# A change to a kernel

A Trainium2 kernel in raw Bass. Each change is traced through the code before it is run; then its result is given, and at the end why.

## The inputs

From the reference program:

~~~python
D_MODEL = 1024
BATCH = 1
SEQ = 1024
DEPTH = 1
DEC_BATCH = 8
DEC_SEQ = 16
PAST_LEN = 512
CHUNK = 64
N_META = 16
HEAD_DIM = 64
FOX_HEADS = 8
SWA_HEADS = 8
SWA_KV_HEADS = 2
WINDOW = 128
WINDOW_CHUNKS = WINDOW // CHUNK
SWA_BUF = min(WINDOW, PAST_LEN)
D_FF = 4 * D_MODEL
ROPE_THETA = 10000.0
Q_BLOCK = 128
EPS = 1e-6
FORGET_BIAS_INIT = 3.0
FOX_W = FOX_HEADS * HEAD_DIM
SWA_QW = SWA_HEADS * HEAD_DIM
SWA_KVW = SWA_KV_HEADS * HEAD_DIM
IN_SIZES = (FOX_W, FOX_W, FOX_W, FOX_HEADS, SWA_QW, SWA_KVW, SWA_KVW, D_MODEL, D_MODEL)
D_IN = sum(IN_SIZES)
kernel_name = "fox_swa_sink_meta_streaming_encoder_step"
_drawn_inputs = setup_inputs
def setup_inputs(seed: int = 0) -> dict:
    key = jax.random.key(seed)
    ks = jax.random.split(key, 20)
    nrm = lambda k, shape, scale: jax.random.normal(k, shape, jnp.float32) * scale
    return {
        'x_prompt': nrm(ks[0], (BATCH, SEQ, D_MODEL), 1.0),
        'x_sample': nrm(ks[1], (DEC_BATCH, DEC_SEQ, D_MODEL), 1.0),
        'cache_fox_k': nrm(ks[2], (DEPTH, DEC_BATCH, PAST_LEN, FOX_HEADS, HEAD_DIM), 1.0),
        'cache_fox_v': nrm(ks[3], (DEPTH, DEC_BATCH, PAST_LEN, FOX_HEADS, HEAD_DIM), 1.0),
        'cache_fox_logf': jax.nn.log_sigmoid(FORGET_BIAS_INIT + nrm(ks[4], (DEPTH, DEC_BATCH, PAST_LEN, FOX_HEADS), 1.0)),
        'cache_swa_k': nrm(ks[5], (DEPTH, DEC_BATCH, SWA_BUF, SWA_KV_HEADS, HEAD_DIM), 1.0),
        'cache_swa_v': nrm(ks[6], (DEPTH, DEC_BATCH, SWA_BUF, SWA_KV_HEADS, HEAD_DIM), 1.0),
        'meta_tokens': nrm(ks[7], (N_META, D_MODEL), 1.0),
        'w_in': nrm(ks[8], (DEPTH, D_MODEL, D_IN), D_MODEL ** -0.5),
        'b_forget': FORGET_BIAS_INIT + nrm(ks[9], (DEPTH, FOX_HEADS), 0.1),
        'attn_sinks': nrm(ks[10], (DEPTH, SWA_HEADS), 0.5),
        'w_o_fox': nrm(ks[11], (DEPTH, FOX_W, D_MODEL), FOX_W ** -0.5),
        'w_o_swa': nrm(ks[12], (DEPTH, SWA_QW, D_MODEL), SWA_QW ** -0.5),
        'w_out': nrm(ks[13], (DEPTH, D_MODEL, D_MODEL), D_MODEL ** -0.5),
        'g_pre_mix': 1.0 + nrm(ks[14], (DEPTH, D_MODEL), 0.05),
        'g_post_mix': 1.0 + nrm(ks[15], (DEPTH, D_MODEL), 0.05),
        'g_pre_mlp': 1.0 + nrm(ks[16], (DEPTH, D_MODEL), 0.05),
        'g_post_mlp': 1.0 + nrm(ks[17], (DEPTH, D_MODEL), 0.05),
        'w_up': nrm(ks[18], (DEPTH, D_MODEL, D_FF), D_MODEL ** -0.5),
        'w_down': nrm(ks[19], (DEPTH, D_FF, D_MODEL), D_FF ** -0.5),
    }
def setup_inputs(seed=0):
    import zlib
    import numpy as np
    out = dict(_drawn_inputs(seed))
    spreads = {}
    factors = {'attn_sinks': 8.0}
    for name, (base, spread) in spreads.items():
        noise = np.random.default_rng([zlib.crc32(name.encode()), seed]).standard_normal(out[name].shape)
        drawn = base * np.exp(spread * noise) if base else spread * noise
        out[name] = __import__('jax').numpy.asarray(drawn.astype(out[name].dtype))
    for name, factor in factors.items():
        out[name] = (out[name] * factor).astype(out[name].dtype)
    return out
~~~

## The kernel

This version passes the check below. Parts that the changes do not touch are left out, as marked.

~~~python
from contextlib import ExitStack
import concourse.bass as bass
from concourse import mybir
P = 128
F32 = mybir.dt.float32
F32R = mybir.dt.float32r
ALU = mybir.AluOpType
ACT = mybir.ActivationFunctionType
AX_X = mybir.AxisListType.X
D = 1024
KT = D // P
META, SEQ, STREAMS, NEW = 16, 1024, 8, 16
PAST, SBUF_WIN = 512, 128
SAMPLE = STREAMS * NEW
TOK = SEQ + SAMPLE
NT = META + TOK
KEYS = META + SEQ
S0 = KEYS
HEADS, DH = 8, 64
# ... lines 20 to 41 left out
ITEMS = 64
GROUPS = ITEMS // 2
STEPS = ITEMS + 3
KVB = [P * j for j in range(9)] + [KEYS]
def u_q(p):
    return 3 * p + 1
# ... lines 48 to 55 left out
def fox_w(i):
    return META + P * (i + 1)
# ... lines 58 to 80 left out
TURN, V_ROUND, K_ROUND, HI = {}, {}, {}, {}
# ... lines 82 to 102 left out
SWA_PRE, HI_PRE = number_rounds()
SWA_RB = SWA_PRE + 4
# ... lines 105 to 110 left out
        self.slot = b % 2
        self.nth = b // 2 + (per // 2) * it if per else b // 2
def layer(nc, I, O, scratch):
    o_scr, sig_scr, h_scr = scratch
    keep = ExitStack()
    with keep:
        def sb(name, shape, dt=F32, ctx=keep):
            return ctx.enter_context(nc.sbuf_tensor(name, shape, dt))
        def sem(name):
            return keep.enter_context(nc.semaphore(name))
        gb = [keep.enter_context(nc.psum_tensor(f"gb{c}", [P, 512], F32)) for c in range(3)]
        sc = [keep.enter_context(nc.psum_tensor(f"sc{c}", [P, 512], F32)) for c in range(2)]
        tp = [keep.enter_context(nc.psum_tensor(f"tp{c}", [P, 512], F32)) for c in range(2)]
        po = keep.enter_context(nc.psum_tensor("po", [P, 512], F32))
# ... lines 125 to 129 left out
        ident = sb("ident", [P, P])
# ... lines 131 to 136 left out
        mx, nm, ssum, rinv = small[:, 0:12], small[:, 12:16], small[:, 16:20], small[:, 20:24]
# ... lines 138 to 165 left out
        A2 = ExitStack()
        nA = [None, sb("nA1", [P, NT], ctx=A2)]
        kk = [sb(f"kk{s}", [P, KEYS], F32R, A2) for s in range(2)]
        qs = [sb(f"qs{s}", [P, 1024], F32R, A2) for s in range(2)]
        A0 = ExitStack()
        lz, le, lw_, ll, ld = (sb(f"lf{c}", [8, NT], ctx=A0) for c in range(5))
        lone, cum_lf = sb("lone", [8, KEYS], ctx=A0), sb("cum_lf", [8, KEYS], ctx=A0)
        A0.close()
# ... lines 174 to 180 stand in the diff
        nB = sb("nB", [P, NT], ctx=A2)
        nC = sb("nC", [P, NT], ctx=A2)
        oT = osT_rl[:, 0:SEQ]
        sh = u[0][:, 512:912]
        A2.close()
        A3 = ExitStack()
        kc, vc, kw, vw = ([None, None] for _ in range(4))
        qz = sb("qz", [P, 640], ctx=A3)
        qzs = sb("qzs", [P, P], ctx=A3)
        kc[1], vc[1] = sb("kc1", [P, 4 * 512], ctx=A3), sb("vc1", [P, 4 * 512], ctx=A3)
        kw[1], vw[1] = sb("kw1", [P, P], ctx=A3), sb("vw1", [P, P], ctx=A3)
        KcT = sb("KcT", [P, 4 * 512], ctx=A3)
        KwT = sb("KwT", [P, P], ctx=A3)
        kvn = sb("kvn", [P, 10 * NEW], ctx=A3)
        vn = sb("vn", [NEW, 5 * P], ctx=A3)
        Ps = sb("Ps", [P, 5 * P], ctx=A3)
        Pw = sb("Pw", [P, 272], ctx=A3)
        PTs = sb("PTs", [P, 8 * P], ctx=A3)
# ... lines 199 to 205 stand in the diff
        A3.close()
        A2k.close()
        A.close()
# ... lines 209 to 247 left out
        raw_full = [sem(f"raw_full{s}") for s in range(2)]
        w_hi, w_lo = sem("w_hi"), sem("w_lo")
        gemm_done = sem("gemm_done")
        bank_free = [sem(f"bank_free{c}") for c in range(3)]
        tp_full = sem("tp_full")
        tp_free = [sem(f"tp_free{s}") for s in range(2)]
        tp_hi = sem("tp_hi")
        sc_full, sc_free = sem("sc_full"), sem("sc_free")
        cst_in, cst_r, id_in, gpre_in = sem("cst_in"), sem("cst_r"), sem("id_in"), sem("gpre_in")
        x_in = [sem(f"x_in{t}") for t in range(10)]
        g_in, ssq_done, rstd_done, x_chain = sem("g_in"), sem("ssq_done"), sem("rstd_done"), sem("x_chain")
        sq_done, xs_done, x_hi, x_lo = sem("sq_done"), sem("xs_done"), sem("x_hi"), sem("x_lo")
        lf_chain, lf_act, lf_done, cum_out = sem("lf_chain"), sem("lf_act"), sem("lf_done"), sem("cum_out")
        ckb_in = [sem(f"ckb_in{h}") for h in range(2)]
        zero_s, one_set, tail_zero = sem("zero_s"), sem("one_set"), sem("tail_zero")
# ... lines 263 to 269 stand in the diff
        sig_done, sig_out = sem("sig_done"), sem("sig_out")
        rope_sh, rope_a, rope_b = sem("rope_sh"), sem("rope_a"), sem("rope_b")
        vb_kept, qb_kept, kb_out = sem("vb_kept"), sem("qb_kept"), sem("kb_out")
        c_in = [sem(f"c_in{e}") for e in range(2)]
        sam_free, s_stage, s_cs, s_red = sem("sam_free"), sem("s_stage"), sem("s_cs"), sem("s_red")
        s_exp, s_sum, s_scl = sem("s_exp"), sem("s_sum"), sem("s_scl")
        sg_in = [sem(f"sg_in{e}") for e in range(2)]
        o_hi, o_lo, m_sum, m_hi, m_lo = sem("o_hi"), sem("o_lo"), sem("m_sum"), sem("m_hi"), sem("m_lo")
        wo_hi, wo_lo = sem("wo_hi"), [sem(f"wo_lo{e}") for e in range(2)]
        g2_in, g3_in, rv_done = sem("g2_in"), sem("g3_in"), sem("rv_done")
        xr_in = [sem(f"xr_in{e}") for e in range(2)]
        dn_full, dn_free = sem("dn_full"), sem("dn_free")
        hT_full, hT_free, h_hi = sem("hT_full"), [sem(f"hT_free{e}") for e in range(2)], sem("h_hi")
        h_done, hn_done, sq_a, sq_b = sem("h_done"), sem("hn_done"), sem("sq_a"), sem("sq_b")
        h_out = [sem(f"h_out{e}") for e in range(2)]
        u_hi, u_sq, u_lo, d_hi, d_lo = sem("u_hi"), sem("u_sq"), sem("u_lo"), sem("d_hi"), sem("d_lo")
        yn_done, y_done, y_out = sem("yn_done"), [sem(f"y_done{e}") for e in range(2)], sem("y_out")
        def cols_of(w, c0, reg=None, step=0):
            v = w.rearrange("(k p) n -> p k n", p=P)
            cs_ = bass.ds(reg * step + c0, P) if step else slice(c0, c0 + P)
# ... lines 290 to 302 left out
        def hi(act, U, used=None):
# ... lines 304 to 306 left out
            nc.scalar.activation(wh[U.slot][:, :], raw[U.slot][:, :], ACT.Copy).then_inc(w_hi, 1)
        def lo(pool, U):
            pool.wait_ge(w_hi, U.n + 1)
            nc.gpsimd.tensor_tensor(wl[U.slot][:, :], raw[U.slot][:, :], wh[U.slot][:, :].bitcast(F32),
                                    ALU.subtract).then_inc(w_lo, 1)
        def gemm(pe, U, c, cols, between=()):
# ... lines 313 to 333 left out
        def four(bank):
            return bank[:, :].rearrange("p (j n) -> p j n", j=4)
        XROWS = [META] + [P] * 9
        XCOL = [0] + [META + P * t for t in range(9)]
        XSRC = [I["meta_tokens"]] + [I["x_prompt"][0, P * t:P * t + P, :] for t in range(8)] + [
            I["x_sample"].rearrange("b l d -> (b l) d")]
        def norm_sp(sp):
            sp.dma_start(ident[:, :], I["cst"][:, C_ID:C_ID + P]).then_inc(id_in, 16)
# ... lines 342 to 357 left out
        def norm_act(act):
# ... lines 359 to 372 left out
            for t in range(10):
                for later_ in between.get(t, ()):
                    square(later_)
                n, c0 = XROWS[t], XCOL[t]
                for h in range(2):
                    act.wait_ge(tp_full, 2 * t + h + 1)
                    nc.scalar.activation(Xh3[:, 4 * h:4 * h + 4, c0:c0 + n], four(tp[h])[:, :, 0:n],
                                         ACT.Copy).then_inc(x_hi, 1)
# ... lines 381 to 398 left out
        def norm_dve(v):
# ... lines 400 to 402 left out
            for t in range(11):
# ... lines 404 to 415 left out
                if t >= 1:
                    s, n, c0 = t - 1, XROWS[t - 1], XCOL[t - 1]
# ... lines 418 to 444 left out
        class Count:
            def __init__(self, b, per=0, it=0):
                self.slot = b % 2
                self.n = b + per * it if per else b
                self.half = b // 2 + (per // 2) * it if per else b // 2
        def later(base, d):
            return Count(base[0] + d, base[1], base[2])
        def positive(x):
            return not isinstance(x, int) or x > 0
        def round_fill(pe, R, blocks, n=P, m=P):
            if positive(R.half):
                pe.wait_ge(tp_free[R.slot], R.half)
            for j, src in enumerate(blocks):
                last = nc.tensor.transpose(four(tp[R.slot])[0:n, j, 0:m], src, ident[0:m, 0:m])
            last.then_inc(tp_full, 1)
# ... lines 460 to 470 left out
        def part(t, reg, size, c0=0):
# ... lines 472 to 553 left out
        def unit_kept(eng, m):
            for c in range(3):
                eng.wait_ge(bank_free[c], m + 1)
        def q_keep(act, m, c, p):
            a, b = CHUNK_ALL[c]
            if c == 0 and p >= 2:
                act.wait_ge(q_kept, p - 1)
                act.wait_ge(q_lo, 8 * (p - 1))
            gemm_wait(act, Unit(m), c)
            nc.scalar.activation(nA[p % 2][:, a:b], gb[c][:, 0:b - a], ACT.Copy, scale=-SCALE).then_inc(bank_free[c], 1)
        def k_keep(v, m, c, p):
            a, b = CHUNK_ALL[c]
            if c == 0 and p >= 1:
                v.wait_ge(k_kept, p)
                v.wait_ge(k_hi, 2 * p)
                v.wait_ge(tp_full, K_ROUND[p - 1][-1] + 1)
            gemm_wait(v, Unit(m), c)
            nc.vector.tensor_copy(nB[:, a:b], gb[c][:, 0:b - a]).then_inc(bank_free[c], 1)
        def v_keep(v, m, c, p):
            a, b = CHUNK_ALL[c]
            if c == 0 and p >= 1:
                v.wait_ge(v_kept, p)
                v.wait_ge(tp_full, V_ROUND[p - 1][-1] + 1)
            gemm_wait(v, Unit(m), c)
            nc.vector.tensor_copy(nC[:, a:b], gb[c][:, 0:b - a]).then_inc(bank_free[c], 1)
        def vb_keep(v, c):
            a, b = CHUNK_ALL[c]
            if c == 0:
                v.wait_ge(q_kept, 4)
                v.wait_ge(q_hi, 32)
            gemm_wait(v, Unit(U_VB), c)
            nc.vector.tensor_copy(nA[1][:, a:b], gb[c][:, 0:b - a]).then_inc(bank_free[c], 1)
        def gate_act(act, U, c, g):
# ... lines 587 to 589 left out
            nc.scalar.activation(sig[:, 384 * c:384 * c + 384], gb[c][:, 0:384], ACT.Tanh,
                                 scale=0.5).then_inc(bank_free[c], 1)
# ... lines 592 to 599 left out
        def rope_act(act, U, c, m, scale):
            a, b = CHUNK_ALL[c]
            gemm_wait(act, U, c)
            if positive(m):
                act.wait_ge(rope_b, m)
            for h in range(4):
                o = h ^ 1
                nc.scalar.activation(sh[32 * h:32 * h + 32, 0:b - a], gb[c][32 * o:32 * o + 32, 0:b - a],
                                     ACT.Copy, scale=scale).then_inc(rope_sh, 1)
        def rope_dve(v, U, c, m, scale, dst):
            a, b = CHUNK_ALL[c]
            v.wait_ge(rope_sh, m * 4 + 4)
            nc.vector.scalar_tensor_tensor(dst[:, a:b], gb[c][:, 0:b - a], scale, nB[:, a:b],
                                           ALU.mult, ALU.mult).then_inc(bank_free[c], 1)
        def rope_pool(pool, U, c, m, dst):
            a, b = CHUNK_ALL[c]
            pool.wait_ge(rope_sh, m * 4 + 4)
            nc.gpsimd.tensor_tensor(sh[:, 0:b - a], sh[:, 0:b - a], nC[:, a:b], ALU.mult).then_inc(rope_a, 1)
# ... lines 618 to 638 stand in the diff
                act.wait_ge(sc_full, FOX_CH[8 * H - 8])
            unit_kept(act, u_k(H // 2))
            nc.scalar.activation(kk[H % 2][hp, :], nB[hp, 0:KEYS], ACT.Copy).then_inc(k_hi, 1)
        def k_split_dve(v, H):
            hp = slice(DH * (H % 2), DH * (H % 2) + DH)
            lp = slice(DH - DH * (H % 2), P - DH * (H % 2))
            v.wait_ge(k_hi, H + 1)
            nc.vector.tensor_tensor(kk[H % 2][lp, :], nB[hp, 0:KEYS], kk[H % 2][hp, :].bitcast(F32),
                                    ALU.subtract).then_inc(k_lo, 1)
# ... lines 648 to 654 left out
        def fox_scores_pe(pe, n):
            H, i = fox_at(n)
            w, M = fox_w(i), n // 4
            if n % 4 == 0:
                pe.wait_ge(q_lo, 2 * M + 2)
# ... lines 660 to 671 left out
        def fox_max_dve(v, n):
            H, i = fox_at(n)
            us, ms, parts = u[n % 2], 3 * (n % 4), fox_chunks(i)
            if n >= 2:
                v.wait_ge(tp_full, TURN[n - 2][-1] + 1)
            if i == 0:
                v.wait_ge(ckb_in[H % 2], 16 * (H // 2) + 16)
            for j, (a, b) in enumerate(parts):
                C = Count(FOX_CH[n] + j)
# ... lines 681 to 684 left out
                nc.vector.tensor_tensor_reduce(us[:, a:b], sc[C.slot][:, 0:b - a], ckb[H % 2][:, a:b], 1.0, least,
                                               ALU.add, ALU.min, mx[:, ms + j:ms + j + 1]).then_inc(sc_free, 1)
        def fox_exp_act(act, n):
            us, m = u[n % 2][:, 0:fox_w(n % 8)], 3 * (n % 4) + len(fox_chunks(n % 8)) - 1
            act.wait_ge(sc_free, FOX_CH[n + 1])
            nc.scalar.activation(us, us, ACT.Exp, bias=mx[:, m:m + 1], scale=-1.0,
                                 accum_out=ssum[:, n % 4:n % 4 + 1]).then_inc(p_done, 1)
# ... lines 692 to 705 stand in the diff
                pool.wait_ge(tp_full, TURN[n - 2][-1] + 1)
# ... lines 707 to 716 stand in the diff
            if n == 0 and j == 0:
                act.wait_ge(cum_out, 16)
            if n % 2 == 0 and j == 0 and n >= 2:
                act.wait_ge(pv_done, n // 2)
            R = Count(TURN[n][j])
            act.wait_ge(tp_full, R.n + 1)
            nc.scalar.activation(PTh3[:, a:b, x:x + P], four(tp[R.slot])[:, 0:b - a, :], ACT.Copy).then_inc(tp_hi, 1)
        def fox_turned_dve(v, n, j):
            a, b = four_by_four(n % 8 + 2)[j]
            x = P * (n % 2)
            R = Count(TURN[n][j])
            v.wait_ge(tp_hi, HI[R.n])
            nc.vector.tensor_tensor(PTl3[:, a:b, x:x + P], four(tp[R.slot])[:, 0:b - a, :],
                                    PTh3[:, a:b, x:x + P].bitcast(F32), ALU.subtract).then_inc(tp_free[R.slot], 1)
        def fox_values_pe(pe, G):
            H, e = G // 4, G % 4
            rounds_read(pe, [Count(r) for n in (2 * G, 2 * G + 1) for r in TURN[n]])
            if G % 8 == 0:
                rounds_read(pe, [Count(r) for r in V_ROUND[G // 8]])
            if G >= 2:
                pe.wait_ge(o_done, G - 1)
            o = 2 * P * (G % 2)
# ... lines 739 to 744 left out
        def half_act(act, G, done):
            o = 2 * P * (G % 2)
            act.wait_ge(pv_done, G + 1)
            act.wait_ge(o_done, done)
            nc.scalar.activation(tmp[0:DH, :], po[DH:P, o:o + 2 * P], ACT.Copy).then_inc(o_half, 1)
        def fox_out_dve(v, G):
# ... lines 751 to 754 left out
            v.wait_ge(o_half, G + 1)
            nc.vector.tensor_tensor(oT[DH * (H % 2):DH * (H % 2) + DH, 2 * P * e:2 * P * e + 2 * P], po[0:DH, o:o + 2 * P],
                                    tmp[0:DH, :], ALU.add).then_inc(o_done, 1)
        def fox_store_o(sp, H):
            sp.wait_ge(o_done, 4 * H + 4)
# ... lines 760 to 768 left out
        def v_round_act(act, p, r):
# ... lines 770 to 773 left out
            act.wait_ge(tp_full, R.n + 1)
            nc.scalar.activation(Vs4[:, :, 4 * r:b, 0:DH], heads_of(tp[R.slot], 0, b - 4 * r), ACT.Copy).then_inc(tp_hi, 1)
            w = P * len(KVB[4 * r:4 * r + 4])
            nc.scalar.activation(tm[:, 512 * r:512 * r + w], tp[R.slot][:, 0:w], ACT.Copy).then_inc(tp_hi, 1)
        def v_round_dve(v, p, r):
            R, b = Count(V_ROUND[p][r]), min(4 * r + 4, 9)
            v.wait_ge(tp_hi, HI[R.n])
            nc.vector.tensor_tensor(Vs4[:, :, 4 * r:b, DH:P], heads_of(tp[R.slot], 0, b - 4 * r),
                                    Vs4[:, :, 4 * r:b, 0:DH].bitcast(F32), ALU.subtract).then_inc(tp_free[R.slot], 1)
        def k_round_act(act, p, r):
# ... lines 784 to 786 left out
            act.wait_ge(tp_full, R.n + 1)
            w = P * len(KVB[4 * r:4 * r + 4])
            nc.scalar.activation(tm[:, 512 * r:512 * r + w], tp[R.slot][:, 0:w], ACT.Copy).then_inc(tp_free[R.slot], 1)
        def kv_store(sp, p, rounds, p_out, s_out):
# ... lines 791 to 793 left out
            sp.dma_start(part(O[p_out][SEQ:KEYS, :], p, P), tm[0:META, SEQ:SEQ + P]).then_inc(kv_out, 16)
            sp.dma_start(part(O[s_out], p, P), tm[:, 9 * P:10 * P]).then_inc(kv_out, 16)
        def fox_pe(pe):
            for s in range(STEPS):
# ... lines 798 to 802 left out
                if 0 <= n < ITEMS:
                    for j in range(len(TURN[n])):
# ... lines 805 to 808 left out
                if s < ITEMS:
# ... lines 810 to 820 left out
                    k_round_pe(pe, p, t - 5)
                fill_pe(pe, FOX_FILL, FOX_FILL_UNITS, s, at_, fill)
        def fox_act(act):
# ... lines 824 to 829 stand in the diff
                    for j in range(len(TURN[n])):
                        fox_turned_act(act, n, j)
                if s < ITEMS:
                    fox_exp_act(act, s)
                if p < 4 and t in (2, 3):
                    for r in ((0, 1) if t == 2 else (2,)):
# ... lines 836 to 843 stand in the diff
                    if m in GATES:
                        gate_act(act, Unit(m), c, GATES.index(m))
                    elif m == U_KB:
                        rope_act(act, Unit(m), c, c, 1.0)
                    elif m in (u_q(1), u_q(2), u_q(3)):
# ... lines 849 to 851 left out
        def fox_dve(v):
            for s in range(STEPS):
                p, t = divmod(s, 16)
# ... lines 855 to 870 stand in the diff
                    fox_out_dve(v, s // 2 - 2)
                for m, c in FOX_ENDS[s]:
                    if m == U_KB:
# ... lines 874 to 877 left out
                    elif m in (u_v(1), u_v(2), u_v(3)):
                        v_keep(v, m, c, (m - 1) // 3)
                    elif m in (u_k(1), u_k(2), u_k(3)):
                        k_keep(v, m, c, (m - 1) // 3)
        def fox_keep_pool(pool, p, m, sem_, dst, src, sign):
            unit_kept(pool, m)
            nc.gpsimd.tensor_scalar(part(dst, p, P), src[:, S0:S0 + P], sign, None, ALU.mult).then_inc(sem_, 1)
        def fox_pool(pool):
            pool.wait_ge(lf_done, 1)
            for s in range(STEPS):
                p, t = divmod(s, 16)
                if s < ITEMS:
# ... lines 890 to 903 left out
        def fox_sp(sp):
            for s in range(STEPS):
# ... lines 906 to 919 left out
                if s == 58:
                    sp.wait_ge(tp_full, K_ROUND[3][-1] + 1)
# ... lines 922 to 928 left out
        def pre_round_pe(pe, j):
# ... lines 930 to 932 left out
            if j == 2:
                pe.wait_ge(rope_b, 3)
            if j < 3:
                src = [nA[1][:, c:c + P] for c in vb_blocks] + [kbT[:, S0 - P:S0], kbT[:, S0:S0 + P]]
                round_fill(pe, R, src[4 * j:4 * j + 4])
                return
            pe.wait_ge(tp_free[R.slot], R.half)
            for n, c0 in enumerate(KVB):
                last = nc.tensor.transpose(tp[R.slot][:, 8 * n:8 * n + 8], lfq[:, c0:c0 + P], ident[0:8, 0:8])
            last.then_inc(tp_full, 1)
# ... lines 943 to 947 left out
        def pre_act(act):
            act.wait_ge(rope_b, 3)
            for g in range(2):
                gp = slice(DH * g, DH * g + DH)
                nc.scalar.activation(kk[g][gp, :], kbT[gp, 0:KEYS], ACT.Copy).then_inc(k_hi, 1)
            hi(act, Unit(U_VB + 2))
            act.wait_ge(pv_done, GROUPS)
            for c in range(3):
                rope_act(act, Unit(U_QB0), c, 3 + c, -SCALE)
                if c < 2:
# ... lines 958 to 964 stand in the diff
            nc.scalar.activation(lfT[:, :], tp[R.slot][:, 0:80], ACT.Copy).then_inc(tp_free[R.slot], 1)
        def pre_round_act(act, j):
            R = Count(SWA_PRE + j)
            act.wait_ge(tp_full, R.n + 1)
            if j == 0:
                nc.scalar.activation(Vs4[0:META, :, 0:1, 0:DH], heads_of(tp[R.slot], 0, 1)[0:META], ACT.Copy).then_inc(tp_hi, 1)
            a, b = (1, 4) if j == 0 else (0, 4) if j == 1 else (0, 1)
            nc.scalar.activation(Vs4[:, :, 4 * j + a:4 * j + b, 0:DH], heads_of(tp[R.slot], a, b), ACT.Copy).then_inc(tp_hi, 1)
            nc.scalar.activation(vball[:, 512 * j:512 * j + 512], tp[R.slot][:, :], ACT.Copy).then_inc(tp_hi, 1)
        def pre_dve(v):
            for c in range(3):
                vb_keep(v, c)
            for g in range(2):
                gp, lp = slice(DH * g, DH * g + DH), slice(DH - DH * g, P - DH * g)
                v.wait_ge(k_hi, 8 + g + 1)
                nc.vector.tensor_tensor(kk[g][lp, :], kbT[gp, 0:KEYS], kk[g][gp, :].bitcast(F32),
                                        ALU.subtract).then_inc(k_lo, 1)
            for c in range(3):
                rope_dve(v, Unit(U_QB0), c, 3 + c, -SCALE, nA[0])
                if c < 2:
# ... lines 985 to 991 stand in the diff
            if j == 0:
                nc.vector.tensor_tensor(Vs4[0:META, :, 0:1, DH:P], heads_of(tp[R.slot], 0, 1)[0:META],
                                        Vs4[0:META, :, 0:1, 0:DH].bitcast(F32), ALU.subtract).then_inc(vs_done, 1)
            a, b = (1, 4) if j == 0 else (0, 4) if j == 1 else (0, 1)
            nc.vector.tensor_tensor(Vs4[:, :, 4 * j + a:4 * j + b, DH:P], heads_of(tp[R.slot], a, b),
                                    Vs4[:, :, 4 * j + a:4 * j + b, 0:DH].bitcast(F32), ALU.subtract).then_inc(tp_free[R.slot], 1)
        def pre_pool(pool):
            lo(pool, Unit(U_VB + 2))
            unit_kept(pool, U_VB)
            nc.gpsimd.tensor_copy(vbs[:, :], nA[1][:, S0:S0 + P]).then_inc(vb_kept, 1)
            for c in range(3):
                rope_pool(pool, Unit(U_QB0), c, 3 + c, nA[0])
            lo(pool, Unit(U_QB0 + 2))
        def pre_sp(sp):
            load(sp, Unit(U_VB + 4), parts_of(U_VB + 4))
            for j in range(4):
                round_read(sp, Count(SWA_PRE + j))
# ... lines 1009 to 1012 left out
            sp.dma_start(O["fox_f_p"][SEQ:KEYS, :], lfT[0:META, 64:72]).then_inc(kb_out, 16)
            sp.dma_start(O["fox_f_s"], lfT[:, 72:80]).then_inc(kb_out, 16)
# ... lines 1015 to 1046 stand in the diff
            for a, b, c in ((0, META + P, 0),) if i == 0 else ((0, META, 0), (META, META + 2 * P, s0)):
                nc.tensor.matmul(bank[:, a:b], qs[M % 2][:, qc:qc + P], kk[g][:, c:c + b - a], start=True, stop=False)
                last = nc.tensor.matmul(bank[:, a:b], qs[M % 2][:, 512 + qc:512 + qc + P], kk[g][:, c:c + b - a],
                                        start=False, stop=True)
            last.then_inc(sc_full, 1)
        def swa_max_dve(v, n):
            u_, i, h = swa_at(n)
            b, bias = (META + P, T_BAND0) if i == 0 else (META + 2 * P, T_BAND)
            C, ms = Count(SWA_CB + n), 3 * (n % 4)
            if n >= 2:
                v.wait_ge(tp_full, SWA_RB + n - 1)
            v.wait_ge(sc_full, C.n + 1)
            nc.vector.tensor_tensor_reduce(u[n % 2][:, 0:b], sc[C.slot][:, 0:b], cst[:, bias:bias + b], 1.0,
                                           nsink[:, 2 * u_ + h:2 * u_ + h + 1], ALU.add, ALU.min,
                                           mx[:, ms:ms + 1]).then_inc(sc_free, 1)
# ... lines 1062 to 1069 stand in the diff
            us, m = u[n % 2][:, 0:META + P + 1 if i == 0 else META + 2 * P + 1], 3 * (n % 4)
            act.wait_ge(sc_free, SWA_CB + n + 1)
            act.wait_ge(sink_set, n + 1)
            nc.scalar.activation(us, us, ACT.Exp, bias=mx[:, m:m + 1], scale=-1.0,
                                 accum_out=ssum[:, n % 4:n % 4 + 1]).then_inc(p_done, 1)
# ... lines 1075 to 1082 stand in the diff
        def swa_turned_act(act, n):
            a, b, x = swa_place(n)
            R = Count(SWA_RB + n)
            if n % 2 == 0 and n >= 4:
                act.wait_ge(pv_done, GROUPS + n // 2 - 1)
            act.wait_ge(tp_full, R.n + 1)
            nc.scalar.activation(PTh3[:, a:b, x:x + P], four(tp[R.slot])[:, 0:b - a, :], ACT.Copy).then_inc(tp_hi, 1)
        def swa_turned_dve(v, n):
            a, b, x = swa_place(n)
            R = Count(SWA_RB + n)
            v.wait_ge(tp_hi, HI_SWA + n + 1)
            nc.vector.tensor_tensor(PTl3[:, a:b, x:x + P], four(tp[R.slot])[:, 0:b - a, :],
                                    PTh3[:, a:b, x:x + P].bitcast(F32), ALU.subtract).then_inc(tp_free[R.slot], 1)
        def swa_values_pe(pe, G):
            u_, i = G // 8, G % 8
            rounds_read(pe, [Count(SWA_RB + 2 * G), Count(SWA_RB + 2 * G + 1)])
            if G == 0:
                pe.wait_ge(vs_done, 1)
                rounds_read(pe, [Count(SWA_PRE + 1), Count(SWA_PRE + 2)])
            pe.wait_ge(o_done, GROUPS + max(2 * G - 2, 0))
            o, b0 = 2 * P * (G % 2), 3 * (G % 2)
            for t, (k, blk) in enumerate(((META, 0), (P, 1)) if i == 0 else ((META, 0), (P, i), (P, i + 1))):
                vs = Vs4[0:k, u_ // 2, blk, :]
                nc.tensor.matmul(po[:, o:o + 2 * P], vs, PTh3[0:k, b0 + t, :], start=(t == 0), stop=False)
                last = nc.tensor.matmul(po[:, o:o + 2 * P], vs, PTl3[0:k, b0 + t, :], start=False, stop=(t == (1 if i == 0 else 2)))
            last.then_inc(pv_done, 1)
        def swa_out_dve(v, G):
            u_, i = G // 8, G % 8
            o = 2 * P * (G % 2)
            if G == 0:
                v.wait_ge(o_out[0], 16 * 4)
                v.wait_ge(o_out[1], 16 * 4)
            elif i % 4 == 0:
                v.wait_ge(o_out[i // 4], 16 * (4 + u_))
            v.wait_ge(o_half, GROUPS + G + 1)
            for h in range(2):
                nc.vector.tensor_tensor(oT[DH * h:DH * h + DH, P * i:P * i + P], po[0:DH, o + P * h:o + P * h + P],
                                        tmp[0:DH, P * h:P * h + P], ALU.add).then_inc(o_done, 1)
        def swa_store_o(sp, u_, x):
            sp.wait_ge(o_done, GROUPS + 16 * u_ + 8 * x + 8)
            sp.dma_start(o_scr[FOX_W + P * u_:FOX_W + P * u_ + P, 512 * x:512 * x + 512],
# ... lines 1124 to 1146 stand in the diff
                    else:
                        u_ = (m - 17) // 2
# ... lines 1149 to 1166 stand in the diff
                        if c == 0 and u_ == 1:
                            v.wait_ge(vb_kept, 1)
# ... lines 1169 to 1174 stand in the diff
                g, r = (2 * u_ + h) // 4, (2 * u_ + h) % 4
                nc.vector.tensor_scalar(qbs[DH * g:DH * g + DH, P * r:P * r + P], nA[u_ % 2][DH * h:DH * h + DH, S0:S0 + P],
# ... lines 1177 to 1184 stand in the diff
                        rope_pool(pool, Unit(m), c, 3 + 3 * u_ + c, nA[u_ % 2])
                    if c == 2:
# ... lines 1187 to 1194 stand in the diff
                            gate_store(sp, Unit(m), GATES.index(m))
                        if m <= 24:
                            load(sp, Unit(m + 4), parts_of(m + 4))
                if s == 58:
                    sp.wait_ge(rope_b, 15)
                    sp.wait_ge(q_lo, 32 + 4 * 15 + 4)
                    sp.wait_ge(qb_kept, 8)
                    sam_caches(sp, Sam(0, 0))
            swa_store_o(sp, 3, 1)
# ... lines 1204 to 1243 left out
        def sam_pool(pool, it):
            for e in range(2):
# ... lines 1246 to 1255 left out
                for h in range(2):
                    hp = slice(DH * h, DH * h + DH)
# ... lines 1258 to 1261 left out
                    nc.gpsimd.tensor_copy(qz3[hp, :, NEW * h:NEW * h + NEW], b_cols(qTs[hp, :], 4, S.b)).then_inc(s_stage, 1)
                    nc.gpsimd.tensor_copy(qzs4[hp, :, h, :], b_cols(qbs[hp, :], 4, S.b)).then_inc(s_stage, 1)
# ... lines 1264 to 1271 left out
        def sam_rest_pe(pe, S, following):
                e, U = S.e, S.U
                def turn_f():
                    R = S.round(5)
                    pe.wait_ge(tp_free[R.slot], R.half)
                    for t in range(4):
                        last = nc.tensor.transpose(tp[R.slot][0:8, P * t:P * t + P], clf[:, 32 * e + 8 * t:32 * e + 8 * t + 8], ident[:, :])
                    last.then_inc(tp_full, 1)
                def turn_new(R, ks):
                    pe.wait_ge(s_stage, S.b * 8 + 8)
                    pe.wait_ge(tp_free[R.slot], R.half)
                    for t, k in enumerate(ks):
                        last = nc.tensor.transpose(tp[R.slot][0:NEW, P * t:P * t + P], kvn[:, NEW * k:NEW * k + NEW], ident[:, :])
                    last.then_inc(tp_full, 1)
# ... lines 1286 to 1348 left out
        def sam_rest_dve(v, S, following):
# ... lines 1350 to 1384 left out
            for h in range(2):
                hp = slice(DH * h, DH * h + DH)
# ... lines 1387 to 1417 left out
        def sg_load(sp, s, f, reg=None):
# ... lines 1419 to 1489 left out
        def mix_tile_dve(v, M, between=None):
# ... lines 1491 to 1631 left out
        def early(g, j, down):
# ... lines 1633 to 1703 left out
        def mlp_up_act(act, g, j, c):
# ... lines 1705 to 1710 left out
            us = slice(TOK * j + 384 * c, TOK * j + 384 * c + 384)
            nc.scalar.activation(Uh[:, us], rl[m % 2], ACT.Square).then_inc(u_hi, 1)
        def mlp_up_dve(v, g, j, c):
            m = 3 * j + c
            us = slice(TOK * j + 384 * c, TOK * j + 384 * c + 384)
# ... lines 1716 to 1720 left out
            nc.vector.tensor_tensor(Ul[:, us], rl2, Uh[:, us].bitcast(F32), ALU.subtract).then_inc(u_lo, 1)
        U_B = 2
        def mlp_down_pe(pe, g, t, h):
# ... lines 1724 to 1731 left out
            for j in range(GRP):
                us = slice(TOK * j + P * t, TOK * j + P * t + P)
# ... lines 1734 to 1770 left out
        def end_dve(v, t):
# ... lines 1772 to 1778 left out
            nc.vector.scalar_tensor_tensor(yt, yt, one(62), gend[:, :], ALU.mult, ALU.mult).then_inc(yn_done, 1)
# ... lines 1780 to 1831 left out
        def _(act):
            norm_act(act)
            hi(act, Unit(2))
            lf_act_(act)
# ... lines 1836 to 1842 stand in the diff
                    k_split_act(act, 0)
            fox_act(act)
            pre_act(act)
# ... lines 1846 to 1890 left out
        @block.vector
        def _(v):
            norm_dve(v)
# ... lines 1894 to 1900 stand in the diff
            for c in range(3):
                v_keep(v, 3, c, 0)
# ... lines 1903 to 2024 left out
def tables():
# ... lines 2026 to 2039 left out
    half = DH // 2
# ... lines 2041 to 2060 left out
    arrays, I = {}, {}
# ... lines 2062 to 2064 left out
        I[name] = nc.dram_tensor(f"in_{name}", a.shape, F32, kind="ExternalInput").ap()
    for name in ("w_in", "w_o_fox", "w_o_swa", "w_out", "w_up", "w_down"):
        I[name] = I[name].rearrange("o k n -> (o k) n")
# ... lines 2068 to 2077 left out
~~~

## The check

Each version is built for the chip and then run in the instruction-level simulator with its race detector on. The run must end, and the outputs must be finite and agree with the reference within bounds. A version can fail by a data race, a semaphore race, a deadlock, NaN or inf, wrong values, a read of memory that it has not written, or a refusal by the build. The simulator fills memory that was never written with NaN and refuses most reads of bytes that still belong to an earlier tile.

## Change 1, to the kernel above

~~~diff
--- before.py
+++ after.py
@@ -174,7 +174,6 @@
         Vs = sb("Vs", [P, 18 * P], F32R, A2)
         u = [sb(f"u{s}", [P, 9 * P], ctx=A2) for s in range(2)]
         tmp = sb("tmp", [P, 2 * P], ctx=A2)
-        dg = [sb(f"dg{s}", [P, P], ctx=A2) for s in range(2)]
         PTh = sb("PTh", [P, 18 * P], F32R, A2)
         PTl = sb("PTl", [P, 18 * P], F32R, A2)
         nA[0] = sb("nA0", [P, NT], ctx=A2)
@@ -199,7 +198,7 @@
         one8 = sb("one8", [8, 512], ctx=A3)
         lf16 = sb("lf16", [8, NEW], ctx=A3)
         cs = sb("cs", [8, 528], ctx=A3)
-        sb("before_first_caches", [P, 3328], ctx=A3)
+        sb("before_first_caches", [P, 3072], ctx=A3)
         clf = sb("clf", [P, 2 * 32], ctx=A3)
         kw[0], vw[0] = sb("kw0", [P, P], ctx=A3), sb("vw0", [P, P], ctx=A3)
         kc[0], vc[0] = sb("kc0", [P, 4 * 512], ctx=A3), sb("vc0", [P, 4 * 512], ctx=A3)
@@ -263,7 +262,7 @@
         q_kept, k_kept, v_kept = sem("q_kept"), sem("k_kept"), sem("v_kept")
         q_hi, q_lo, k_hi, k_lo, vs_done = sem("q_hi"), sem("q_lo"), sem("k_hi"), sem("k_lo"), sem("vs_done")
         kv_out, tab_in = sem("kv_out"), sem("tab_in")
-        p_done, sum_inv, dg_done = sem("p_done"), sem("sum_inv"), sem("dg_done")
+        p_done, sum_inv, p_scaled = sem("p_done"), sem("sum_inv"), sem("p_scaled")
         pv_done, o_half, o_done = sem("pv_done"), sem("o_half"), sem("o_done")
         o_out = [sem(f"o_out{x}") for x in range(2)]
         sink_set = sem("sink_set")
@@ -618,21 +617,22 @@
             pool.wait_ge(rope_a, m + 1)
             pool.wait_ge(bank_free[c], U.n + 1)
             nc.gpsimd.tensor_tensor(dst[:, a:b], dst[:, a:b], sh[:, 0:b - a], ALU.add).then_inc(rope_b, 1)
-        def q_split_act(act, M):
+        def q_split_act(act, M, y):
             p, h, c0 = M // 4, M % 4 // 2, META + 512 * (M % 2)
-            if M >= 2:
+            if M >= 2 and y == 0:
                 act.wait_ge(sc_full, FOX_CH[4 * M - 4])
-            unit_kept(act, u_q(p))
-            for x in (0, DH):
-                nc.scalar.activation(qs[M % 2][x:x + DH, 0:512], nA[p % 2][DH * h:DH * h + DH, c0:c0 + 512],
-                                     ACT.Copy).then_inc(q_hi, 1)
-        def q_split_dve(v, M):
+            if y == 0:
+                unit_kept(act, u_q(p))
+            x = DH * (h ^ y)
+            nc.scalar.activation(qs[M % 2][x:x + DH, 0:512], nA[p % 2][DH * h:DH * h + DH, c0:c0 + 512],
+                                 ACT.Copy).then_inc(q_hi, 1)
+        def q_split_dve(v, M, y):
             p, h, c0 = M // 4, M % 4 // 2, META + 512 * (M % 2)
             hp = slice(DH * h, DH * h + DH)
-            v.wait_ge(q_hi, 2 * M + 2)
-            for x in (0, DH):
-                nc.vector.tensor_tensor(qs[M % 2][x:x + DH, 512:1024], nA[p % 2][hp, c0:c0 + 512],
-                                        qs[M % 2][hp, 0:512].bitcast(F32), ALU.subtract).then_inc(q_lo, 1)
+            x = DH * (h ^ y)
+            v.wait_ge(q_hi, 2 * M + 1 + y)
+            nc.vector.tensor_tensor(qs[M % 2][x:x + DH, 512:1024], nA[p % 2][hp, c0:c0 + 512],
+                                    qs[M % 2][hp, 0:512].bitcast(F32), ALU.subtract).then_inc(q_lo, 1)
         def k_split_act(act, H):
             hp = slice(DH * (H % 2), DH * (H % 2) + DH)
             if H >= 2:
@@ -692,14 +692,10 @@
         def inv_dve(v, n):
             v.wait_ge(p_done, n + 1)
             nc.vector.reciprocal(rinv[:, n % 4:n % 4 + 1], ssum[:, n % 4:n % 4 + 1]).then_inc(sum_inv, 1)
-            v.wait_ge(sum_inv, n + 1)
-            nc.vector.tensor_scalar(dg[n % 2][:, :], ident[:, :], rinv[:, n % 4:n % 4 + 1], None, ALU.mult).then_inc(dg_done, 1)
-        def turn_pe(pe, R, n, cols):
-            if positive(R.half):
-                pe.wait_ge(tp_free[R.slot], R.half)
-            for j, c in enumerate(cols):
-                last = nc.tensor.matmul(four(tp[R.slot])[:, j, :], u[n % 2][:, c:c + P], dg[n % 2][:, :], start=True, stop=True)
-            last.then_inc(tp_full, 1)
+        def scale_act(act, n, w):
+            us = u[n % 2][:, 0:w]
+            act.wait_ge(sum_inv, n + 1)
+            nc.scalar.activation(us, us, ACT.Copy, scale=rinv[:, n % 4:n % 4 + 1]).then_inc(p_scaled, 1)
         def fox_tail_pool(pool, n):
             i = n % 8
             if n >= 2:
@@ -707,10 +703,10 @@
             nc.gpsimd.memset(u[n % 2][:, fox_w(i):P * (i + 2)], 0.0).then_inc(tail_zero, 1)
         def fox_turn_pe(pe, n, j):
             if j == 0:
-                pe.wait_ge(dg_done, n + 1)
+                pe.wait_ge(p_scaled, n + 1)
                 pe.wait_ge(tail_zero, n + 1)
             a, b = four_by_four(n % 8 + 2)[j]
-            turn_pe(pe, Count(TURN[n][j]), n, [P * m for m in range(a, b)])
+            round_fill(pe, Count(TURN[n][j]), [u[n % 2][:, P * m:P * m + P] for m in range(a, b)])
         def fox_turned_act(act, n, j):
             a, b = four_by_four(n % 8 + 2)[j]
             x = P * (n % 2)
@@ -824,6 +820,8 @@
             for s in range(STEPS):
                 p, t = divmod(s, 16)
                 n = s - 2
+                if 0 <= s - 1 < ITEMS:
+                    scale_act(act, s - 1, fox_w((s - 1) % 8))
                 if s >= 4 and s % 2 == 0:
                     half_act(act, s // 2 - 2, s // 2 - 2)
                 if 0 <= n < ITEMS:
@@ -836,8 +834,8 @@
                         v_round_act(act, p, r)
                 if p < 4 and t in (5, 6, 7):
                     k_round_act(act, p, t - 5)
-                if s % 4 == 1 and (s + 3) // 4 < 16:
-                    q_split_act(act, (s + 3) // 4)
+                if s % 4 in (1, 2) and (s + 3) // 4 < 16:
+                    q_split_act(act, (s + 3) // 4, s % 4 - 1)
                 if s % 8 == 4 and (s + 4) // 8 < 8:
                     k_split_act(act, (s + 4) // 8)
                 for m, c in FOX_ENDS[s]:
@@ -855,16 +853,19 @@
                 n = s - 2
                 if 0 <= s - 1 < ITEMS:
                     inv_dve(v, s - 1)
-                if 0 <= n < ITEMS:
-                    for j in range(len(TURN[n])):
-                        fox_turned_dve(v, n, j)
+                early = 1 if 0 <= n < ITEMS and len(TURN[n]) == 3 else 0
+                if early:
+                    fox_turned_dve(v, n, 0)
                 if s < ITEMS:
                     fox_max_dve(v, s)
+                if 0 <= n < ITEMS:
+                    for j in range(early, len(TURN[n])):
+                        fox_turned_dve(v, n, j)
                 if p < 4 and t in (2, 3):
                     for r in ((0, 1) if t == 2 else (2,)):
                         v_round_dve(v, p, r)
-                if s % 4 == 2 and (s + 2) // 4 < 16:
-                    q_split_dve(v, (s + 2) // 4)
+                if s % 4 in (2, 3) and (s + 2) // 4 < 16:
+                    q_split_dve(v, (s + 2) // 4, s % 4 - 2)
                 if s % 8 == 5 and (s + 3) // 8 < 8:
                     k_split_dve(v, (s + 3) // 8)
                 if s >= 4 and s % 2 == 0:
@@ -958,7 +959,8 @@
                     for j in ((0, 1), (2,))[c]:
                         pre_round_act(act, j)
                 if c == 1:
-                    qb_split_act(act, 0)
+                    for y in range(4):
+                        qb_split_act(act, 0, y)
             hi(act, Unit(U_QB0 + 2))
             R = Count(SWA_PRE + 3)
             act.wait_ge(tp_full, R.n + 1)
@@ -985,7 +987,8 @@
                     for j in ((0, 1), (2,))[c]:
                         pre_round_dve(v, j)
                 if c == 1:
-                    qb_split_dve(v, 0)
+                    for y in range(4):
+                        qb_split_dve(v, 0, y)
         def pre_round_dve(v, j):
             R = Count(SWA_PRE + j)
             v.wait_ge(tp_hi, HI_PRE + (3, 5, 7)[j])
@@ -1015,32 +1018,30 @@
             load(sp, Unit(U_QB0 + 4), parts_of(U_QB0 + 4))
         def swa_at(n):
             return n // 16, n % 16 // 2, n % 2
-        def qb_split_act(act, M):
-            u_, c0 = M // 4, META + 2 * P * (M % 4)
-            if M >= 2:
+        def qb_split_act(act, M, y):
+            u_, c0, h = M // 4, META + 2 * P * (M % 4), y // 2
+            if M >= 2 and y == 0:
                 act.wait_ge(sc_full, SWA_CB + 4 * M - 4)
-            act.wait_ge(rope_b, 3 + 3 * u_ + (0, 1, 1, 2)[M % 4] + 1)
-            for h in range(2):
-                for x in (0, DH):
-                    nc.scalar.activation(qs[M % 2][x:x + DH, 2 * P * h:2 * P * h + 2 * P],
-                                         nA[u_ % 2][DH * h:DH * h + DH, c0:c0 + 2 * P], ACT.Copy).then_inc(q_hi, 1)
-        def qb_split_dve(v, M):
-            u_, c0 = M // 4, META + 2 * P * (M % 4)
-            v.wait_ge(q_hi, 32 + 4 * M + 4)
-            for h in range(2):
-                hp = slice(DH * h, DH * h + DH)
-                for x in (0, DH):
-                    nc.vector.tensor_tensor(qs[M % 2][x:x + DH, 512 + 2 * P * h:512 + 2 * P * h + 2 * P],
-                                            nA[u_ % 2][hp, c0:c0 + 2 * P],
-                                            qs[M % 2][hp, 2 * P * h:2 * P * h + 2 * P].bitcast(F32),
-                                            ALU.subtract).then_inc(q_lo, 1)
+            if y == 0:
+                act.wait_ge(rope_b, 3 + 3 * u_ + (0, 1, 1, 2)[M % 4] + 1)
+            x = DH * (h ^ (y % 2))
+            nc.scalar.activation(qs[M % 2][x:x + DH, 2 * P * h:2 * P * h + 2 * P],
+                                 nA[u_ % 2][DH * h:DH * h + DH, c0:c0 + 2 * P], ACT.Copy).then_inc(q_hi, 1)
+        def qb_split_dve(v, M, y):
+            u_, c0, h = M // 4, META + 2 * P * (M % 4), y // 2
+            hp = slice(DH * h, DH * h + DH)
+            x = DH * (h ^ (y % 2))
+            v.wait_ge(q_hi, 32 + 4 * M + y + 1)
+            nc.vector.tensor_tensor(qs[M % 2][x:x + DH, 512 + 2 * P * h:512 + 2 * P * h + 2 * P],
+                                    nA[u_ % 2][hp, c0:c0 + 2 * P], qs[M % 2][hp, 2 * P * h:2 * P * h + 2 * P].bitcast(F32),
+                                    ALU.subtract).then_inc(q_lo, 1)
         def swa_scores_pe(pe, n):
             u_, i, h = swa_at(n)
             g, M = u_ // 2, n // 4
             if n == 0:
                 pe.wait_ge(k_lo, 10)
-            if n % 4 == 0:
-                pe.wait_ge(q_lo, 32 + 4 * M + 4)
+            if n % 4 < 2:
+                pe.wait_ge(q_lo, 32 + 4 * M + 2 + 2 * h)
             bank = chunk_slot(pe, Count(SWA_CB + n))
             qc = 2 * P * h + P * (i % 2)
             s0 = META + P * (i - 1)
@@ -1062,8 +1063,10 @@
         def swa_sink_pool(pool, n):
             u_, i, h = swa_at(n)
             b = META + P if i == 0 else META + 2 * P
-            if n >= 2:
+            if n >= 2 and i == 0:
                 pool.wait_ge(tp_full, SWA_RB + n - 1)
+            elif n >= 2:
+                pool.wait_ge(p_done, ITEMS + n - 1)
             nc.gpsimd.tensor_copy(u[n % 2][:, b:b + 1], nsink[:, 2 * u_ + h:2 * u_ + h + 1]).then_inc(sink_set, 1)
         def swa_exp_act(act, n):
             u_, i, h = swa_at(n)
@@ -1075,8 +1078,8 @@
         def swa_slices(i):
             return (0, META) if i == 0 else (0, META, META + P)
         def swa_turn_pe(pe, n):
-            pe.wait_ge(dg_done, ITEMS + n + 1)
-            turn_pe(pe, Count(SWA_RB + n), n, swa_slices(n % 16 // 2))
+            pe.wait_ge(p_scaled, ITEMS + n + 1)
+            round_fill(pe, Count(SWA_RB + n), [u[n % 2][:, c:c + P] for c in swa_slices(n % 16 // 2)])
         def swa_place(n):
             x, b = P * (n % 2), 3 * (n // 2 % 2)
             return b, b + len(swa_slices(n % 16 // 2)), x
@@ -1124,23 +1127,26 @@
                          oT[:, 512 * x:512 * x + 512]).then_inc(o_out[x], 16)
         def swa_pe(pe):
             for s in range(STEPS):
-                if s >= 4 and s % 2 == 0:
-                    swa_values_pe(pe, s // 2 - 2)
                 if 0 <= s - 2 < ITEMS:
                     swa_turn_pe(pe, s - 2)
                 if s < ITEMS:
                     swa_scores_pe(pe, s)
+                if s >= 5 and s % 2:
+                    swa_values_pe(pe, s // 2 - 2)
                 fill_pe(pe, SWA_FILL, SWA_FILL_UNITS, s, 0, SWA_FILL[s])
+            swa_values_pe(pe, GROUPS - 1)
         def swa_act(act):
             for s in range(STEPS):
-                if s >= 4 and s % 2 == 0:
-                    half_act(act, GROUPS + s // 2 - 2, GROUPS + 2 * (s // 2 - 2))
+                if 0 <= s - 1 < ITEMS:
+                    scale_act(act, ITEMS + s - 1, META + P if (s - 1) % 16 < 2 else META + 2 * P)
                 if 0 <= s - 2 < ITEMS:
                     swa_turned_act(act, s - 2)
+                if s >= 6 and s % 2 == 0:
+                    half_act(act, GROUPS + s // 2 - 3, GROUPS + 2 * (s // 2 - 3))
                 if s < ITEMS:
                     swa_exp_act(act, s)
-                if s % 4 == 1 and (s + 3) // 4 < 16:
-                    qb_split_act(act, (s + 3) // 4)
+                if s // 4 + 1 < 16:
+                    qb_split_act(act, s // 4 + 1, s % 4)
                 for m, c in SWA_ENDS[s]:
                     if m in GATES:
                         gate_act(act, Unit(m), c, GATES.index(m))
@@ -1149,18 +1155,19 @@
                         rope_act(act, Unit(m), c, 3 + 3 * u_ + c, -SCALE)
                     if c == 2:
                         hi(act, Unit(m + 2))
+            half_act(act, 2 * GROUPS - 1, GROUPS + 2 * (GROUPS - 1))
         def swa_dve(v):
             for s in range(STEPS):
                 if 0 <= s - 1 < ITEMS:
                     inv_dve(v, ITEMS + s - 1)
+                if s < ITEMS:
+                    swa_max_dve(v, s)
                 if 0 <= s - 2 < ITEMS:
                     swa_turned_dve(v, s - 2)
-                if s < ITEMS:
-                    swa_max_dve(v, s)
-                if s % 4 == 2 and (s + 2) // 4 < 16:
-                    qb_split_dve(v, (s + 2) // 4)
-                if s >= 4 and s % 2 == 0:
-                    swa_out_dve(v, s // 2 - 2)
+                if 1 <= s and (s - 1) // 4 + 1 < 16:
+                    qb_split_dve(v, (s - 1) // 4 + 1, (s - 1) % 4)
+                if s >= 6 and s % 2 == 0:
+                    swa_out_dve(v, s // 2 - 3)
                 for m, c in SWA_ENDS[s]:
                     if m not in GATES:
                         u_ = (m - 17) // 2
@@ -1169,6 +1176,7 @@
                         rope_dve(v, Unit(m), c, 3 + 3 * u_ + c, -SCALE, nA[u_ % 2])
                 if s % 16 == 10:
                     qbs_dve(v, s // 16)
+            swa_out_dve(v, GROUPS - 1)
         def qbs_dve(v, u_):
             v.wait_ge(rope_b, 3 + 3 * u_ + 3)
             for h in range(2):
@@ -1177,8 +1185,10 @@
                                         -1.0, None, ALU.mult).then_inc(qb_kept, 1)
         def swa_pool(pool):
             for s in range(STEPS):
-                if s < ITEMS:
-                    swa_sink_pool(pool, s)
+                if s == 0:
+                    swa_sink_pool(pool, 0)
+                if s + 1 < ITEMS:
+                    swa_sink_pool(pool, s + 1)
                 for m, c in SWA_ENDS[s]:
                     if m not in GATES:
                         u_ = (m - 17) // 2
@@ -1187,8 +1197,8 @@
                         lo(pool, Unit(m + 2))
         def swa_sp(sp):
             for s in range(STEPS):
-                if s >= 12 and s % 8 == 4:
-                    swa_store_o(sp, (s - 12) // 16, (s - 12) // 8 % 2)
+                if s >= 13 and s % 8 == 5:
+                    swa_store_o(sp, (s - 13) // 16, (s - 13) // 8 % 2)
                 for m, c in SWA_ENDS[s]:
                     if c == 2:
                         if m in GATES:
@@ -1836,7 +1846,8 @@
             for c in range(3):
                 q_keep(act, 1, c, 0)
             hi(act, Unit(3))
-            q_split_act(act, 0)
+            for y in range(2):
+                q_split_act(act, 0, y)
             for n in (4, 5):
                 hi(act, Unit(n))
                 if n == 4:
@@ -1894,7 +1905,8 @@
             for c in range(3):
                 lf_dve_z(v, c)
             lf_dve(v)
-            q_split_dve(v, 0)
+            for y in range(2):
+                q_split_dve(v, 0, y)
             for c in range(3):
                 k_keep(v, 2, c, 0)
             k_split_dve(v, 0)
~~~

### Trace

**1. The hunks in order.**
- `dg` (2×512 bytes) leaves A2. The pad `before_first_caches` goes from 3328 to 3072 floats.
- `dg_done` becomes `p_scaled`.
- `q_split_*` gains `y` and is spread over two steps (`qs`, `q_hi`, `q_lo`).
- `inv_dve` loses the diagonal. `scale_act` scales `u[n % 2]` in place. Turns use `round_fill` with `ident`.
- `fox_act` gains the scale. `fox_dve` puts max before most `fox_turned_dve` calls.
- `qb_split_*` gains `y` in 0..3. `swa_scores_pe` waits twice per M.
- `swa_sink_pool` waits on `p_done` for i>0 and runs one step early.
- SWA values, half, out and store move later, with tails. The prologues loop over `y`.

**2. Space.** Counted in floats from the start of A2: nA1 1168, kk 2080, qs 2048, Vs 2304, u 2304, tmp 256 give 10160. PTh formerly began at 10416 and now begins at 10160, so PTl begins at 12464 (was 12720). A3 up to `cs` ends at 11088, so `clf` begins at 14160 (was 14416). Does the early load at s=58 hit PTl? `clf` lies at PTl offset 1696 in both versions. SWA uses six blocks of 256, which is 1536 floats. The cache slots stay clear of it, and nA0, nB and nC shift by the same 1024 bytes. `one8` (10032..10544) spanned tmp, dg and PTh before and spans tmp and PTh now. The waits of its writer are left out, but they already had to cover both neighbours.

**3. Fox q split.** ACT: s=1 gives M=1,y=0; s=2 gives M=1,y=1; the last are s=57,58 with M=15. DVE: s=2,3 up to 58,59. With h=1, y=0 writes x=64, which is exactly `hp`; DVE waits `2 * M + 1 + y`, so the hi half it reads exists. y=1 reads the same `hp` and writes the other half. PE at n=4 wants q_lo 4, produced at DVE s=3. The slot is guarded by `FOX_CH[4 * M - 4]` at y=0, and y=1 sits behind it on ACT. `q_keep` wants 8(p-1): eight increments per p still. Both SBUF inputs of the subtract start at `hp`, one quadrant.

**4. `scale_act`.** Is exp's output visible? exp(n) raises p_done, `inv_dve` waits on it, and scale waits `sum_inv` n+1, so the same-engine dependency passes through semaphores. The Trainium skill on ScalarE allows a [128,1] pointer scale. Reuse of ssum[n%4] follows scale(n-1), which waits for inv. Widths: fox scales to fox_w and the zero tail is disjoint; SWA scales 144 or 272 columns, the last column any slice reads, and leaves the sink out. Totals: 64 fox scales (s=1..64), then ITEMS+n+1 for SWA. max(n+2) waits tp_full of turn n, which waited p_scaled.

The transpose takes fp32 `u` and fp32 `ident` into an fp32 bank, as other rounds do, and yields (u·rinv) transposed, as the diagonal matmul did.

**5. Fox DVE order: a cycle?** max(s) waits for the last turn of s-2. With three rounds the third needs the first freed; `early` frees round 0 before max. With two rounds both slots were freed by step s-1. ACT's turned(n,0) comes after scale(s-1), whose inverse is DVE's first act in step s. Exp(s) waits only for max. PE lines 806-808 and 810-820 are left out; a V round ahead of the scores would now wait for a turned copy behind max. What is printed places `k_round_pe` after the scores, and nothing printed shows V elsewhere.

**6. SWA split.** ACT M=s//4+1, y=s%4: M=1 at s=0..3, M=15 at 56..59. DVE one step later: 1..4 up to 57..60. Slot reuse: y=0 waits SWA_CB+4M-4, all items of M-2. PE item 4M wants 32+4M+2 (DVE step 4M-2); item 4M+1 wants 32+4M+4 (DVE step 4M, PE step 4M+1). h=1: y=2 writes x=64=hp, y=3 x=0. Offsets match `qc`. M=1 at s=0 follows ACT's `pv_done` GROUPS wait, so fox scores are over.

M=4 now needs rope_b 7 at ACT s=12 instead of 13, and rope_act of that chunk must lie in an earlier step. SWA_ENDS is left out. If fills 19..26 are evenly spread (24 chunks over 64 steps), that chunk is the first, near s=2. Conversely, u=3's rope overwrites nA[1], whose last split is DVE s=28. That chunk would be the thirteenth, near s=34. Neither collides on that estimate.

**7. Sink early.** Item n with i≥1 writes column 272 after p_done ITEMS+n-1, the increment of exp(n-2). Does anyone still use 272? scale(n-2) stops at 272 exclusive, and so does turn(n-2): its last slice is 144..271. For n-2 with i=0 everything ends at 145. For i=0 column 144 is inside the old row, and the tp_full wait is kept. Items 0 and 1 have no wait, but `pre_pool` ropes needed rope_sh issued after ACT's pv_done GROUPS.

Cycle: pool at s=15 waits for turn 14, PE step 16. That needs scale(14) at the start of ACT step 15 and PE's step 15 fill, whose w_lo was issued one unit earlier. At s=16, turn 15 needs scale(15) at the start of ACT step 16, ahead of any rope wait there. No loop is seen.

**8. SWA values, half, out.** PE G at s=2G+5: s=5 gives 0, 65 gives 30, tail 31. ACT and DVE at 2G+6: s=66 gives 30, tail 31. The final o_done wait is GROUPS+62, right for two increments per group. turned_act(n even) wants values n/2-2, PE step n+1, before ACT step n+2. Values G want out(G-2), DVE step 2G+2. Within `po` the waits are the old ones, with only the steps moved.

DVE max(s) before turned(s-2): turn(s-2) needs tp_free of s-4, DVE step s-2.

**9. Stores.** s=13 gives (0,0), 61 gives (3,0), tail (3,1). Overwrite by G=28 (s=62) wants o_out[1] at 16·7, the last being (2,1) at s=53. SP at 58 waits for q_lo 96, now DVE s=60, which needs ACT only to the start of step 60. A gate ending at 58 is stored before this wait, so no loop appears.

**10. Weighing.** No fault follows from the printed lines. The riskiest new access is the early sink write beside an unread row, closed by `pool.wait_ge(p_done, ITEMS + n - 1)` together with slices ending at column 272. The residual risk is the unseen fill schedule and PE round order, where a failure would be a deadlock. The forecast is a pass.

Verdict before the run: it passes the check (chance of passing: 82 in 100).

### Result

The version failed with a data race.

~~~text
PsumBankConflict: PSUM bank conflict (core 0): PE WRITE(po) and the earlier Activation READ(po) both use PSUM bank 7, partitions 64-95, and nothing orders them: the earlier instruction is Activation instruction #494 and engine PE is only synchronized with Activation instructions through #492.
Prior Instruction I-1907 : ACT Activation wait:S[o_done]>=32 out=[dt.float32@tmp_set:[[256, 64], [1, 256]]] in=[dt.float32@po_set+32768:[[512, 64], [1, 256]], 0, 1, 0] func=ActivationFunctionType.Copy  update:S[o_half]++1
Current Instruction I-10990 :  PE Matmult wait:S[o_done]>=32 out=[dt.float32@po_set+256:[[512, 128], [1, 256]]] in=[dt.float32r@PTh_set+768:[[2304, 16], [1, 256]], dt.float32r@Vs_set:[[2304, 16], [1, 128]]] start_tensor_calc=True stop_tensor_calc=False tile_size=(32, 128) tile_position=(0, 0) 
~~~

## Trying a fix

The message pairs `half_act` of SWA G=0 (ACT, `o_done` 32, `po` columns 0-255, partitions 64-127) with the first matmul of values G=1 (PE, `o_done` 32, columns 256-511): one bank, different columns. In `swa_values_pe`, `GROUPS + max(2 * G - 2, 0)` covers only output G-2. Formerly half and out of G-1 stood at step 2G+2, before the turned copies of items 2G and 2G+1 at 2G+2 and 2G+3, so `rounds_read` ordered them. The change moved half and out of G-1 to 2G+4, behind those copies, for every G. The DVE read in `swa_out_dve` is equally exposed. PE must wait for both outputs of G-1; out follows half through `o_half`, so `GROUPS + 2 * G` covers both readers and keeps the new schedule. Fox half and out did not move.

~~~diff
--- before.py
+++ after.py
@@ -1103,5 +1103,5 @@
                 pe.wait_ge(vs_done, 1)
                 rounds_read(pe, [Count(SWA_PRE + 1), Count(SWA_PRE + 2)])
-            pe.wait_ge(o_done, GROUPS + max(2 * G - 2, 0))
+            pe.wait_ge(o_done, GROUPS + 2 * G)
             o, b0 = 2 * P * (G % 2), 3 * (G % 2)
             for t, (k, blk) in enumerate(((META, 0), (P, 1)) if i == 0 else ((META, 0), (P, i), (P, i + 1))):
~~~

Each values group now starts after both `po` readers of the previous group. A loop is the main risk: values G sits in PE step 2G+5 after its turn and scores, while out G-1 sits in DVE step 2G+4 and needs half G-1 and, of PE, nothing past step 2G+4. The tail waits for 94, which out 30 supplies at s=66. What remains is a fault this one hid, likely in the left-out fill schedule or the hand-over to the sample phase. Chance of passing: 85 in 100.

The patched version passed the check.

The patched version passed; it was not run on a chip. That bears out the cure. The wait adds only order that the shared bank requires, and gives up values G overlapping the reads of G-1. Returning values, half and out together to their old steps should restore the old order too, but that was not run and would undo part of the change.

"before the turned copies of items 2G and 2G+1" holds for ACT only: on DVE the copy of 2G preceded out. That `rounds_read` supplied the order is a guess at left-out lines.

## Why change 1 failed

Two engines must not use one PSUM bank and quadrant together, whatever the columns. The Trainium skill on PSUM states this and reports collisions measured on disjoint columns too, so overlap on a chip does harm. Before the change no `o_done` wait kept the next group behind these reads. The order came, likely through `rounds_read`, from turned copies that DVE issued after the previous group's output.

The trace in hindsight. Step 8 went wrong: "Within `po` the waits are the old ones, with only the steps moved." The `po` waits are indeed unchanged, but they were taken for unchanged ordering. The step never asked what separates G from G-1 in the one bank `po`, declared `[P, 512]`.

Before the change, `swa_out_dve(0)` stood at DVE step 4 behind `o_half`, and `swa_turned_dve` for item 3 followed at DVE step 5. The new `s // 2 - 3` puts half and out at step 6, after that copy. Writing ACT step 6, DVE steps 5 and 6 and PE step 7 side by side would have shown the gap.

Step 10 ranked the early sink write as the riskiest access and missed this one. Its "No fault follows from the printed lines" was wrong, since the printed `o_done` wait covers only output G-2, and so was its claim that what risk remained would show as a deadlock.

To carry over. When a change delays the readers of a PSUM bank, find for each later write the order that puts it behind every read by another engine of the same bank and quadrant, whatever the columns. If that order came through an unrelated semaphore, recheck it after the move.
